# A change to a kernel

A Trainium2 kernel in Tile. Each change is traced through the code before it is run; then its result is given, and at the end why.

## The inputs

From the reference program:

~~~python
D_MODEL = 1024
BATCH = 1
SEQ = 512
DEPTH = 2
GRID_W = 64
CTX_LEN = 256
HEAD_DIM = 64
GROUP_WIDTH = D_MODEL // 4
MIX_WIDTH = 4 * GROUP_WIDTH
S5_WIDTH = GROUP_WIDTH
S5_CH = 16
S5_GROUPS = S5_WIDTH // S5_CH
S5_STATE = 64
NA_HEADS = GROUP_WIDTH // HEAD_DIM
NA_KR = 8
NA_KC = 16
GQA_Q_HEADS = GROUP_WIDTH // HEAD_DIM
GQA_KV_HEADS = max(GQA_Q_HEADS // 2, 1)
GQA_GROUP = GQA_Q_HEADS // GQA_KV_HEADS
GQA_BLOCK = 128
LRU_WIDTH = GROUP_WIDTH
LRU_BLOCKS = GROUP_WIDTH // HEAD_DIM
LRU_BLOCK_DIM = LRU_WIDTH // LRU_BLOCKS
LRU_CONV = 4
LRU_C = 8.0
D_FF = ((8 * D_MODEL // 3 + 127) // 128) * 128
FFN_RES = 0.5
ROPE_BASE = 10000.0
EPS = 1e-6
N_MOD = 9
IN_SPLITS = (S5_WIDTH,
             NA_HEADS * HEAD_DIM, NA_HEADS * HEAD_DIM, NA_HEADS * HEAD_DIM,
             GQA_Q_HEADS * HEAD_DIM, GQA_KV_HEADS * HEAD_DIM, GQA_KV_HEADS * HEAD_DIM,
             LRU_WIDTH, LRU_WIDTH)
IN_COLS = sum(IN_SPLITS)
~~~

The reference program's inputs, by name, type and shape:

~~~text
x: float32 [1, 512, 1024]
c: float32 [1, 1024]
ctx: float32 [1, 256, 1024]
c_ctx: float32 [1024]
w_ada: float32 [2, 1024, 9216]
b_ada: float32 [2, 9216]
g_ffn1: float32 [2, 1024]
w_ffn1_in: float32 [2, 1024, 5632]
w_ffn1_out: float32 [2, 2816, 1024]
g_mix: float32 [2, 1024]
w_in: float32 [2, 1024, 2048]
w_out: float32 [2, 1024, 1024]
s5_lambda_re: float32 [2, 2, 16, 64]
s5_lambda_im: float32 [2, 2, 16, 64]
s5_log_step: float32 [2, 2, 16]
s5_b_re: float32 [2, 2, 16, 64, 16]
s5_b_im: float32 [2, 2, 16, 64, 16]
s5_c_re: float32 [2, 2, 16, 16, 64]
s5_c_im: float32 [2, 2, 16, 16, 64]
s5_d: float32 [2, 256]
s5_w_glu: float32 [2, 256, 256]
na_rpb: float32 [2, 4, 15, 31]
gqa_q_norm: float32 [2, 64]
gqa_k_norm: float32 [2, 64]
lru_conv_w: float32 [2, 4, 256]
lru_conv_b: float32 [2, 256]
lru_w_a: float32 [2, 2, 4, 64, 64]
lru_b_a: float32 [2, 2, 256]
lru_w_x: float32 [2, 2, 4, 64, 64]
lru_b_x: float32 [2, 2, 256]
lru_lambda: float32 [2, 2, 256]
g_ffn2: float32 [2, 1024]
w_ffn2_in: float32 [2, 1024, 5632]
w_ffn2_out: float32 [2, 2816, 1024]
g_final: float32 [1024]
~~~

## The kernel

This version passes the check below. Parts that the changes do not touch are left out, as marked.

~~~python
import math
from contextlib import ExitStack, contextmanager
import numpy as np
import concourse.bass as bass
import concourse.tile as tile
from concourse import mybir
from concourse._compat import with_exitstack
F32 = mybir.dt.float32
F32R = mybir.dt.float32r
AF = mybir.ActivationFunctionType
ALU = mybir.AluOpType
P = 128
D = 1024
NT = D // P
TL = 512
TC = 256
TT = TL + TC
# ... lines 18 to 28 left out
class Net:
    def __init__(self, ctx, tc, A, out):
# ... lines 31 to 33 left out
        self.const = ent(tc.tile_pool(name="const", bufs=1))
        self.small = ent(tc.tile_pool(name="small", bufs=4))
        self.wraw = ent(tc.tile_pool(name="wraw", bufs=3))
        self.wb = ent(tc.tile_pool(name="wb", bufs=2))
        self.psb = ent(tc.tile_pool(name="psb", bufs=2, space=bass.MemoryType.PSUM))
        self.psm = ent(tc.tile_pool(name="psm", bufs=2, space=bass.MemoryType.PSUM))
        self.pool = ent(tc.tile_pool(name="p", bufs=1))
        self.dram = ent(tc.tile_pool(name="dram", bufs=1, space=bass.MemoryType.DRAM))
        self.uid = 0
    def t(self, tag, dt=F32):
        return self.pool.tile([P, TT + 2], dt, name=self.nm(tag), tag=tag, bufs=SLOTS[tag])
    def bank(self, name, tag="psm"):
        return self.psm.tile([P, 512], F32, name=self.nm(name), tag=tag)
    def nm(self, s):
        self.uid += 1
        return f"{s}_{self.uid}"
    def setup(self):
# ... lines 51 to 61 left out
        self.cos, self.sin = (c.tile([P, TL], F32, name=x) for x in ("cos", "sin"))
# ... lines 63 to 74 left out
        for i, f in enumerate(scale):
            f(0)
            for j in range(6 * i, 6 * i + 6):
                if j < 12:
                    raws[j // 6].append(self.load_rows(j % 6, j // 6))
# ... lines 80 to 111 left out
    def load_vectors(self, l, names=None):
        nc, A = self.nc, self.A
        pk = self.small.tile([P, TT], F32, name=self.nm("pack"), tag="sq", bufs=2)[:, :P]
        if l < 2:
            q = nc.scalar if l == 0 and names == self.FIRST else nc.sync
            r0 = n = 0 if names == self.FIRST else self.row0[self.ROWS[2][0]]
            for name, r in names:
                src = A[name][l]
                if len(src.shape) == 2:
# ... lines 121 to 123 left out
            if names == self.REST:
                for i, name in enumerate(("gqa_q_norm", "gqa_k_norm")):
                    for hh in range(2):
                        q.dma_start(pk[n - r0 + i:n - r0 + i + 1, hh * 64:hh * 64 + 64], A[name][l][None, :])
# ... lines 128 to 133 left out
        ps = self.bank("pv", "pst")
# ... lines 135 to 145 left out
        src = self.A["x"][0, t * P:(t + 1) * P, :] if t < 4 else self.A["ctx"][0, (t - 4) * P:(t - 3) * P, :]
        self.nc.sync.dma_start(raw[:, :512], src[:, b * 512:(b + 1) * 512])
        return raw
    def transpose_rows(self, raws):
        nc = self.nc
        self.h = []
        for j in range(NT):
# ... lines 153 to 157 left out
            (nc.vector.tensor_copy if j % 2 else nc.scalar.copy)(h[:, :TT], ps[:, :TT])
            self.h.append(h)
# ... lines 160 to 167 left out
    def ada_first(self, q0, groups, tags):
        nc = self.nc
        st, kg = {}, groups // 2
        def rows(k0, part=None):
            src = self.A["w_ada"][0, :, q0 * 512:q0 * 512 + 1024].rearrange("(k p) c -> p k c", p=P)
            for k in range(k0, k0 + 2) if part != 1 else ():
                for q in range(2):
                    st[k, q] = self.t(tags[2 * k + q])[:, :512]
                    nc.sync.dma_start(st[k, q], src[:, k, q * 512:(q + 1) * 512])
            if part == 0:
                return
            if k0 == 0:
                st["ps"] = self.bank("pa")
            ps = st["ps"]
            for k in range(k0, k0 + 2):
                for q in range(2):
                    o = 32 * (q * kg + k % kg)
                    nc.tensor.matmul(ps[o:o + 2, :], lhsT=self.s2[:, k, :], rhs=st[k, q], start=(k < kg), stop=(k >= NT - kg))
            if k0 + 2 == NT:
                done()
        def done():
            ps, arow = st["ps"], self.t("z")[:, :512]
            nc.vector.memset(arow, 0.0)
            for q in range(groups):
                nc.scalar.copy(arow[32 * q:32 * q + 2, :], ps[32 * q:32 * q + 2, :])
            pt = self.bank("pt", "pst")
            for b in range(4):
                nc.tensor.transpose(pt[:, b * P:(b + 1) * P], arow[:, b * P:(b + 1) * P], self.ident)
            src = pt.rearrange("p (b q g r) -> p g q b r", b=4, g=kg, q=4 // kg)[:, :, :2, :, 0:2]
            self.ada_add(0, 4 * q0, [src[:, g] for g in range(kg)])
        return [lambda part=None, k=k: rows(k, part) for k in range(0, NT, 2)]
    def ada_add(self, l, c, parts):
        n = parts[0].shape[1] * parts[0].shape[2]
        out = self.mods[l][:, c:c + n, :].rearrange("p (q b) r -> p q b r", b=parts[0].shape[2])
        bias = self.col(l, "b_ada", c, n).rearrange("p (q b) -> p q b", b=parts[0].shape[2]).unsqueeze(3).to_broadcast(list(out.shape))
        for i, x in enumerate(parts):
            self.nc.vector.tensor_tensor(out, x, out if i else bias, ALU.add)
    def ada_steps(self, l, q, ring=None):
        nc = self.nc
        acc = []
        def rows(k0):
            raw = (ring() if ring else self.wraw).tile([P, 4, 512], F32, name=self.nm("wa"), tag="wraw")
            nc.sync.dma_start(raw, self.A["w_ada"][l, k0 * P:(k0 + 4) * P, q * 512:(q + 1) * 512].rearrange("(k p) c -> p k c", p=P))
            for k in range(4):
                for r in range(2):
                    s = self.s2[:, k0 + k, r:r + 1]
                    if k0 + k == 0:
                        acc.append(self.small.tile([P, TT], F32, name=self.nm("acc"), tag="sq", bufs=2)[:, :512])
# ... lines 216 to 218 left out
            if k0:
                done()
        def done():
            ps, arow = self.bank("pa")[:, :256], self.t("z")[:, :256]
            for i in range(4):
                nc.tensor.matmul(ps[32 * i:32 * i + 32], lhsT=self.ones.to_broadcast([P, 32]), rhs=acc[i // 2][:, i % 2 * 256:i % 2 * 256 + 256],
                                 start=True, stop=True)
            nc.scalar.copy(arow, ps)
            pt = self.bank("pt", "pst")[:, :256]
            for b in range(2):
                nc.tensor.transpose(pt[:, b * P:(b + 1) * P], arow[:, b * P:(b + 1) * P], self.ident)
            self.ada_add(l, 4 * q, [pt.rearrange("p (b r h x) -> p h b r x", b=2, r=2, h=2)[:, :, :, :, 0]])
        return [lambda k=k: rows(k) for k in (0, 4)]
    def gain_scale(self, l, gname, mi):
        gs = self.small.tile([P, NT, 2], F32, name=self.nm("gs"), tag="gs", bufs=2)
# ... lines 234 to 236 left out
    def gate(self, l, mi, f):
        gt = self.small.tile([P, NT, 2], F32, name=self.nm("gt"), tag="gt", bufs=2)
        self.nc.vector.tensor_scalar_mul(gt, self.mods[l][:, 8 * mi:8 * mi + 8, :], f)
        return gt
    def segs(self, nt):
        return ((0, TL, 0),) if nt == TL else ((0, TL, 0), (TL, TT, 1))
    def hg_shift(self, j, l, mi):
        h, lo = self.hg[j]
        sh = self.mods[l][:, 8 * mi + j, :]
        self.nc.scalar.copy(h[:, 0:2], sh)
        self.nc.vector.tensor_sub(lo[:, 0:2], sh, h[:, 0:2].bitcast(F32))
    def hg_tile(self, j, l, mi, gs, nt):
# ... lines 249 to 252 left out
        self.hg.append((h, lo))
# ... lines 254 to 261 left out
    def sq_tile(self, j, nt, eng=None):
# ... lines 263 to 265 left out
        else:
            sq = self.small.tile([P, TT], F32, name=self.nm("sq"), tag="sq", bufs=2)
            nc.scalar.square(sq[:, :nt], self.h[j][:, :nt])
            (eng or nc.gpsimd).tensor_add(self.ssq[:, :nt], self.ssq[:, :nt], sq[:, :nt])
    def exp_small(self, pool, out, x):
        V, sh = self.nc.vector, list(out.shape)
        k, r, p = (pool.tile(sh, F32, name=self.nm(t), tag=t + str(sh[1]), bufs=1) for t in ("ex_k", "ex_r", "ex_p"))
        i = pool.tile(sh, mybir.dt.int32, name=self.nm("ex_i"), tag="ex_i" + str(sh[1]), bufs=1)
# ... lines 274 to 285 left out
    def rsqrt(self, r, src, scale):
        V, sh = self.nc.vector, list(r.shape)
        v, t = (self.small.tile([P, int(np.prod(sh[1:]))], F32, name=self.nm(x), tag=x + str(len(sh)), bufs=2) for x in ("rs_v", "rs_t"))
# ... lines 289 to 294 left out
        for _ in range(3):
# ... lines 296 to 298 left out
    def rms_factor(self, nt):
        nc = self.nc
        n = nt // P
        ps = self.bank("pr", "pst")
        for i in range(n):
            nc.tensor.matmul(ps[:, i:i + 1], lhsT=self.ssq[:, i * P:(i + 1) * P], rhs=self.ones, start=True, stop=True)
        r = self.small.tile([P, 8], F32, name=self.nm("r6"), tag="r6")
        self.rsqrt(r[:, :n], ps[:, :n], 1.0 / D)
        for b in range(0, n, 4):
            m = min(4, n - b)
            pb = self.bank("pb", "pst")
# ... lines 310 to 312 left out
            nc.scalar.copy(self.R[:, b * P:(b + m) * P], pb[:, :m * P])
    def wload(self, src, k0, kn, c0, cn=256, pool=None):
# ... lines 315 to 317 left out
    def wsplit(self, raw, kn, o):
# ... lines 319 to 321 left out
        nc.scalar.copy(hi[:, :kn], raw[:, :, o:o + P])
        nc.vector.tensor_sub(lo[:, :kn], raw[:, :, o:o + P], hi[:, :kn].bitcast(F32))
        return hi, lo
    def mm(self, chunks, w, xs, kn):
        nc = self.nc
        hi, lo = w
        for k in range(kn):
            xh, xl = xs(k)
            for i, (wt, xt) in enumerate(((hi, xl), (lo, xh), (hi, xh))):
                for dst, (a, b) in chunks:
                    nc.tensor.matmul(dst, lhsT=wt[:, k, :], rhs=xt[:, a:b], start=(k == 0 and i == 0),
# ... lines 333 to 336 left out
        ps = self.psb.tile([P, 1024], F32, name=self.nm("pi"), tag="psb")
# ... lines 338 to 341 left out
    def in_pair(self, wa, wb, nt, late):
        ps = [self.psb.tile([P, 1024], F32, name=self.nm("pi"), tag="psb") for _ in range(2)]
# ... lines 344 to 349 left out
    def ffn(self, l, w_in, w_out, gate, nt, finish, hooks=(), late=None, ring=None):
# ... lines 351 to 357 left out
        def ff_in(f):
# ... lines 359 to 365 left out
            else:
                pa = self.in_tile(self.wsplit(ra, NT, o), nt)
                if f == 0:
                    pb, pc = self.bank("pi"), self.bank("pi")
# ... lines 370 to 374 left out
            bc = self.small.tile([P, 2], F32, name=self.nm("bc"), tag="bc")
# ... lines 376 to 387 left out
            nc.scalar.copy(uh[:, :nt], tb[:, :nt])
# ... lines 389 to 392 left out
        for gi, fn in enumerate(FF):
# ... lines 394 to 406 left out
            for j in range(NT):
# ... lines 408 to 410 left out
                ps = self.psb.tile([P, 1024], F32, name=self.nm("po"), tag="psb")
                ch = tuple((ps[:, a:b], (a, b)) for a, b, _ in self.segs(nt))
# ... lines 413 to 424 left out
    def last_group(self, w_out, f0, fn, raw, ring, u, gate):
        self.tok = [[self.t("g")[:, :512] for _ in range(2)] for _ in range(4)]
        ws = []
        H = TL // 2
        for j in range(NT):
            if j and j % 2 == 0:
                raw = self.wload(w_out, f0, fn, j * P, pool=ring)
            ws.append(self.split_kept(raw, fn, j))
        for hf in range(2):
            c = slice(hf * H, hf * H + H)
            for j in range(NT):
                ps = self.bank("po")[:, :H] if j % 2 else self.psb.tile([P, 1024], F32, name=self.nm("po"), tag="psb")[:, :H]
# ... lines 437 to 445 left out
    def split_kept(self, raw, kn, j):
# ... lines 447 to 453 left out
        else:
            hi, lo = (self.t("g", F32R)[:, :kn * P].rearrange("p (k c) -> p k c", k=kn) for _ in range(2))
        src = raw[:, :, o:o + P]
        nc.scalar.copy(hi, src)
        nc.vector.tensor_sub(lo, src, hi.bitcast(F32))
        return hi, lo
    def final_tile(self, j, hf, c):
        nc, end = self.nc, j == NT - 1
        sq = self.ssq[:, c]
        if j:
            sq = self.small.tile([P, TT], F32, name=self.nm("sq"), tag="sq", bufs=2)[:, c]
        nc.scalar.square(sq, self.h[j][:, c])
        if j and not (end and hf):
            nc.gpsimd.tensor_add(self.ssq[:, c], self.ssq[:, c], sq)
        self.sq = sq
# ... lines 469 to 476 left out
        ps = self.bank("pf", "pst")
        for i in range(2):
            nc.tensor.transpose(ps[:, i * P:(i + 1) * P], hs[:, i * P:(i + 1) * P], self.ident)
        for i in range(2):
            (nc.scalar.copy if i or end or not hf else nc.vector.tensor_copy)(self.tok[2 * hf + i][j // 4][:, j % 4 * P:j % 4 * P + P],
                                                                    ps[:, i * P:(i + 1) * P])
    def sums(self, hf, c):
        nc = self.nc
        ps = self.bank("pr", "psm")
        for i in range(2):
            for k, t in enumerate((self.ssq[:, c], self.sq)[:hf + 1]):
                nc.tensor.matmul(ps[:, i:i + 1], lhsT=t[:, i * P:(i + 1) * P], rhs=self.ones, start=(k == 0), stop=(k == hf))
        self.r = self.small.tile([P, 8], F32, name=self.nm("r6"), tag="r6")
        self.rsqrt(self.r[:, :2], ps[:, :2], 1.0 / D)
    def final(self, hf):
        nc = self.nc
        for i in range(2):
            for b in range(2):
                t, o = self.tok[2 * hf + i][b], (2 * hf + i) * P
                if (i + b) % 2:
                    nc.scalar.activation(t, t, AF.Copy, scale=self.r[:, i:i + 1])
                else:
                    nc.vector.tensor_scalar_mul(t, t, self.r[:, i:i + 1])
                (nc.scalar if b and hf else nc.sync).dma_start(self.out[0, o:o + P, b * 512:(b + 1) * 512], t)
LOG2PI = 1.0 / (2.0 * math.pi)
PI_1 = 6.28125
PI_2 = 0.0019340515136718750
PI_3 = 2.0 * math.pi - PI_1 - PI_2
NC5 = 95
AHEAD = 2000
# ... lines 507 to 513 stand in the diff
class Mixer:
    def __init__(self, net, l, need_ctx):
        self.n, self.l, self.need_ctx = net, l, need_ctx
        self.nc, self.tc, self.A = net.nc, net.tc, net.A
        self.pin = net.tc.keep_in_program_order
        self.ntq = TT if need_ctx else TL
        self.Y = [None] * NT
        self.out = {}
        self.parts = {}
    def t(self, tag, dt=F32, w=TT):
        return self.n.t(tag, dt)[:, :w]
    def psb(self, name):
        return self.n.psb.tile([P, 1024], F32, name=self.n.nm(name), tag="psb")
    def small_t(self, w, tag, bufs=6):
        return self.n.small.tile([P, w], F32, name=self.n.nm(tag), tag=tag, bufs=bufs)
    def unit_t(self, tag, bufs=3):
        return self.X.tile([P, TT], F32, name=self.n.nm(tag), tag=tag, bufs=bufs)
    def run(self, w_in, w_out, gate, finish):
        n, nt = self.n, self.ntq
        self.w_in = w_in
        n.park()
        side = self.beside()
        for i, (jt, m, tag, way) in enumerate(self.TILES):
            if i % 2 == 0:
                with self.tc.high_priority(offset=AHEAD):
                    raw = n.wload(self.w_in, 0, NT, (jt - jt % 2) * P)
            with self.tc.high_priority(offset=AHEAD):
# ... lines 541 to 544 left out
        for _ in self.units:
# ... lines 546 to 548 left out
    def scratch(self, name):
        if hasattr(self, "X"):
            self.held.__exit__(None, None, None)
        if name:
            self.held = self.tc.tile_pool(name=self.n.nm(name), bufs=1, reuse_waits="tile")
# ... lines 554 to 557 left out
    def beside(self):
        self.scratch("x5")
        lru, s5 = self.lru(), self.s5()
        self.units = self.attention()
        step = lambda g, k=1: lambda: [next(g) for _ in range(k)]
        side = {1: [self.s5_in], 2: [step(lru), step(s5)], 3: [step(s5), step(lru)], 4: [step(s5), step(lru, 2)],
                5: [step(s5), step(lru)], 6: [step(s5), step(lru, 2)], 7: [step(s5), step(lru), self.gqa_norm],
                8: [step(s5), self.gqa_scale], 9: [step(s5), self.gqa_turn], 10: [step(s5), self.lru_gate],
                11: [lambda: self.scratch("pp"), step(self.units, FIRST_UNITS)]}
        for i in range(12, 15):
            side[i] = [step(self.units, UNITS[self.l])]
        return side
    def evac(self, ps, nt, tag, way):
        n, nc = self.n, self.nc
        with self.tc.high_priority(offset=AHEAD):
            bc = n.small.tile([P, 2], F32, name=n.nm("bc"), tag="bc")
            nc.vector.tensor_copy(bc, ps[:, 254:256])
            out = self.t(tag)
            if way:
                rows = lambda v: v[:, :TL].rearrange("p (r c) -> p r c", r=8)
                nc.vector.tensor_mul(by_columns(out[:, :TL], way), rows(ps[:, 256:256 + TL]), rows(n.R))
                if nt > TL:
                    nc.vector.tensor_mul(out[:, TL:nt], ps[:, 256 + TL:256 + nt], n.R[:, TL:nt])
# ... lines 581 to 585 left out
    def split(self, src, nt, tag="l", slow=False):
# ... lines 587 to 590 left out
        else:
            nc.scalar.copy(hi[:, :nt], src[:, :nt])
        (nc.gpsimd if slow else nc.vector).tensor_sub(lo[:, :nt], src[:, :nt], hi[:, :nt].bitcast(F32))
        return hi, lo
    def lru(self):
# ... lines 596 to 598 left out
        for gi, w in enumerate((A["lru_w_a"], A["lru_w_x"])):
# ... lines 600 to 604 left out
            wl.append(t)
        cl = self.small_t(12, "lcl", 1)
# ... lines 607 to 609 left out
        hb = self.small_t(8, "lhb", 1)
        for gi, bn in enumerate(("lru_b_a", "lru_b_x")):
            nc.vector.tensor_scalar_mul(hb[:, 4 * gi:4 * gi + 4], col(l, bn, 0, 4), 0.5)
        self.hl = []
        for ct in range(2):
# ... lines 615 to 618 left out
            for a, b, _ in n.segs(TT):
# ... lines 620 to 622 left out
            st = []
            for dr in range(2):
                k = dr * 2 + ct
                r, i = [], []
                for gi, out in enumerate((r, i)):
                    o = self.t("l")
                    for a, b, _ in n.segs(TT):
                        ps = n.bank("pl", "pst")[:, :b - a]
                        nc.tensor.matmul(ps, lhsT=wl[gi][:, k, :], rhs=xc[:, a:b], start=True, stop=True)
                        nc.scalar.activation(o[:, a:b], ps, AF.Tanh, scale=0.5, bias=hb[:, 4 * gi + k:4 * gi + k + 1])
                    out.append(o)
# ... lines 634 to 640 left out
                st.append((r, i, a, s))
                yield
            for r, i, a, s in st:
                nc.scalar.activation(r, r, AF.Sqrt, scale=0.25)
            for dr, (r, i, a, s) in enumerate(st):
                nc.gpsimd.tensor_mul(i, i, r)
                z = (lambda v: v) if dr == 0 else rev
                last = s[:, TT - 1:TT] if dr == 0 else s[:, TL:TL + 1]
                for c0, c1, init in ((TL, TT, 0.0), (0, TL, last)):
                    nc.vector.tensor_tensor_scan(z(s[:, c0:c1]), z(a[:, c0:c1]), z(i[:, c0:c1]), init, ALU.mult, ALU.add)
            h = st[0][3]
            nc.gpsimd.tensor_add(h[:, :self.ntq], h[:, :self.ntq], st[1][3][:, :self.ntq])
            self.hl.append(h)
# ... lines 654 to 656 left out
    def lru_gate(self):
        nc, nt = self.nc, self.ntq
        for ct in range(2):
# ... lines 660 to 662 left out
            self.Y[6 + ct] = y
    def softplus_neg(self, o, lam):
        nc, n = self.nc, self.n
        ab, y, z, z2, s = (self.small_t(4, x, 1) for x in ("sp_ab", "sp_y", "sp_z", "sp_z2", "sp_s"))
# ... lines 667 to 669 left out
        n.exp_small(n.small, y, ab)
        nc.vector.tensor_scalar_add(z, y, 2.0)
        nc.vector.reciprocal(z, z)
        nc.vector.tensor_mul(z, z, y)
        nc.vector.tensor_mul(z2, z, z)
        nc.vector.memset(s, 1.0 / 17.0)
        for k in (15, 13, 11, 9, 7, 5, 3, 1):
            nc.vector.tensor_mul(s, s, z2)
            nc.vector.tensor_scalar_add(s, s, 1.0 / k)
        nc.vector.tensor_mul(s, s, z)
        nc.vector.tensor_scalar_mul(s, s, 16.0)
        nc.vector.tensor_scalar(o, lam, -1.0, 0.0, ALU.mult, ALU.max)
        nc.vector.scalar_tensor_tensor(o, o, 8.0, s, ALU.mult, ALU.add)
    def scores(self, dst, q, k, a, b):
        kh, kl = k
        self.pin(self.nc.tensor.matmul(dst, lhsT=q, rhs=kl[:, a:b], start=True, stop=False))
        self.pin(self.nc.tensor.matmul(dst, lhsT=q, rhs=kh[:, a:b], start=False, stop=True))
    def softmax(self, p, s, acc, bias=None, r=-1.0):
        nc = self.nc
        mx = self.small_t(1, "mx")
        if bias is None:
            bias = self.n.zero.to_broadcast(list(s.shape))
        nc.vector.tensor_tensor_reduce(p, s, bias, r, 3.0e38, ALU.add, ALU.min, accum_out=mx)
        nc.scalar.activation(p, p, AF.Exp, bias=mx, scale=-1.0, accum_out=acc)
    def transposed(self, dst, blocks, scalar, then=lambda i: i):
        n, nc = self.n, self.nc
# ... lines 696 to 703 stand in the diff
            for i, f in enumerate(prep):
                at.setdefault(max(len(todo) - len(prep) + i, 0), []).append(f)
            todo += units
        m = len(todo)
        for i, k in enumerate(self.ORDER[:4]):
            at.setdefault(m - SPLIT_AT + i, []).append(lambda k=k: self.part(k))
        for i in range(m + LAGS[2]):
            for f in at.get(i, ()):
                f()
            if i == 0:
                yield
            if i == GLU_AT:
                self.s5_glu()
            for stage, lag in enumerate(LAGS):
                if 0 <= i - lag < m:
                    todo[i - lag][stage]()
            yield
    def group(self, units, done):
        st = {}
# ... lines 723 to 738 stand in the diff
                    st["o"] = self.n.bank("po")
# ... lines 740 to 751 stand in the diff
    def factors(self, sm, m):
        n, nc = self.n, self.nc
        rs = self.small_t(8, "rs", 2)
        nc.vector.reciprocal(rs[:, :m], sm[:, :m])
        ps = n.bank("py", "pst")
        for u in range(m):
            nc.tensor.matmul(self.part_of(ps, u), lhsT=rs[:, u:u + 1].to_broadcast([P, 64]), rhs=n.ident, start=True, stop=True)
        f = self.t("e", w=512)[:, :64 * m]
        nc.scalar.copy(f, ps[:, :64 * m])
        return f
    def ctx_units(self, qs, ks, vs, y, r=lambda qi, hh: -1.0):
        nc = self.nc
        units = []
        for u in range(4):
            qi, hh = u // 2, u % 2
            def score(acc, qi=qi, hh=hh):
                ps = self.psb("pc")
                self.scores(ps[:, :TC], qs(hh)[:, TL + qi * P:TL + (qi + 1) * P], ks(hh), TL, TT)
                p = self.unit_t("P")
# ... lines 771 to 777 stand in the diff
        self.nts = (self.ntq, self.ntq, TT)
        self.gq = self.small_t(1, "gq", 1)
        nc.vector.tensor_scalar_mul(self.gq, n.col(self.l, "qk", 0), -0.125)
        pn = n.bank("pn", "pst")
        r = n.small.tile([P, 3, 6, 2], F32, name=n.nm("rq"), tag="rq", bufs=1)
        for i, (src, m) in enumerate(zip(self.gts, self.nts)):
            sq = self.t("l")
            nc.scalar.square(sq[:, :m], src[:, :m])
            for b in range(m // P):
                o = i * 12 + b * 2
                nc.tensor.matmul(pn[:, o:o + 2], lhsT=sq[:, b * P:(b + 1) * P], rhs=n.bones, start=True, stop=True)
        for i, m in enumerate(self.nts):
            nb = m // P
            n.rsqrt(r[:, i, :nb], pn[:, i * 12:i * 12 + 2 * nb].rearrange("p (b h) -> p b h", h=2), 1.0 / 64)
        self.rq = r
        for src, m in zip(self.gts[:2], self.nts):
            nc.scalar.activation(src[:, :m], src[:, :m], AF.Copy, scale=self.gq)
        self.rx = self.t("l")
        nc.scalar.copy(self.rx[:, :TT].rearrange("p (b h c) -> p b h c", h=2, c=64),
                       r[:, 2].unsqueeze(3).to_broadcast([P, 6, 2, 64]))
        v = self.out[11]
        self.gv = self.t("l")
        for b in range(0, 6, 3):
            self.transposed(self.gv[:, b * P:(b + 3) * P], [v[:, i * P:(i + 1) * P] for i in range(b, b + 3)], 1)
    def gqa_scale(self):
        n, nc = self.n, self.nc
        src = self.gts[2]
        for a, b, _ in n.segs(TT):
            pb = n.bank("pb", "pst")
# ... lines 807 to 809 left out
    def gqa_turn(self):
        n, nc = self.n, self.nc
        for src in self.gts:
            pr = n.bank("pr", "pst")
            nc.tensor.matmul(pr, lhsT=n.perm, rhs=src[:, :TL], start=True, stop=True)
            tmp = self.t("l")
            nc.vector.tensor_mul(tmp[:, :TL], pr, n.sin)
            nc.gpsimd.tensor_mul(src[:, :TL], src[:, :TL], n.cos)
            nc.gpsimd.tensor_add(src[:, :TL], src[:, :TL], tmp[:, :TL])
    def stack_q(self, src, nt, scale=1.0, tag="g"):
        nc, out = self.nc, []
        for hh in range(2):
            a, b = 64 * hh, 64 - 64 * hh
# ... lines 823 to 826 left out
            out.append(q)
        return out
    def stack_k(self, src, hh, tag="g"):
        nc = self.nc
        a, b = 64 * hh, 64 - 64 * hh
        kh, kl = self.n.t(tag, F32R), self.n.t(tag, F32R)
        nc.scalar.copy(kh[a:a + 64, :TT], src[a:a + 64, :])
# ... lines 834 to 837 left out
    def stack_ks(self, src):
        nc = self.nc
        kh, kl, kh2, kl2 = (self.n.t("g", F32R) for _ in range(4))
        nc.scalar.copy(kh[:, :TT], src)
        nc.vector.tensor_sub(kl[:, :TT], src, kh[:, :TT].bitcast(F32))
        for k, k2 in ((kh, kh2), (kl, kl2)):
            for a in (0, 64):
                nc.gpsimd.dma_start(k2[a:a + 64, :TT], k[64:128, :TT])
            nc.gpsimd.dma_start(k[64:128, :TT], k[0:64, :TT])
        return (kh, kl), (kh2, kl2)
    def gqa(self, kv):
        n, nc, nt = self.n, self.nc, self.ntq
        keep = {}
        tag = "g" if kv else "e"
        def keys():
            keep["k"] = self.stack_k(self.gts[2], kv, tag)
            self.Y[4 + kv] = self.t("l")
        def queries():
            keep["q"] = self.stack_q(self.gts[kv], nt, tag=tag)
        def v(kt, hh=0):
            return self.gv[:, kt * P + kv * 64:kt * P + kv * 64 + 64]
        units = []
        for u in range(8):
            qi, hh = u // 2, u % 2
            def score(acc, qi=qi, hh=hh):
                ps = self.psb("ps")
                for a, b, _ in n.segs(TT):
                    self.scores(ps[:, a:b], keep["q"][hh][:, qi * P:(qi + 1) * P], keep["k"], a, b)
                p = self.unit_t("P")
# ... lines 867 to 873 stand in the diff
        return [keys, queries], todo
    W0 = (32, 24, 8, 0)
    MV = (2, 1, 1, 0)
    def na_gather(self, head):
        nc, d = self.nc, self.n.rpb
        g = self.t("e")
        rows = g[:, :384].rearrange("(c r) x -> r c x", r=8)
        for rq in range(8):
            src = bass.AP(d.tensor, d.offset + 64 + ((self.l * 4 + head) * 15 + 7 - rq) * 31 - 16, [[1, 16], [31, 8], [1, 48]])
            nc.sync.dma_start(rows[rq].rearrange("c (k m) -> c k m", k=8), src)
        return g[:, :384].rearrange("p (k m) -> p k m", k=8)
    def na_bias(self, gs, v):
        G = self.nc.gpsimd
        bt = [self.t("e", w=512) for _ in range(2)]
        m0 = (16, 8, 0)[v]
        for hh in range(2):
            G.memset(bt[hh][:, 256:512], 0.0)
            G.tensor_add(bt[hh][:, :256].rearrange("p (m k) -> p m k", k=8), gs[hh][:, :, m0:m0 + 32].rearrange("p k m -> p m k"),
                         self.mask[:, v * 256:v * 256 + 256].rearrange("p (m k) -> p m k", k=8))
        return bt
    def na(self, ht):
        n, nc, nt = self.n, self.nc, self.ntq
        keep = {}
        offs = [64 * i for i in range(7)] + [TL, TL + P]
        def bias():
            if ht == 0:
                self.mask = self.t("e")
                nc.sync.dma_start(self.mask, self.A["k_mask"].rearrange("p v k -> p (v k)"))
            keep["gs"] = [self.na_gather(2 * ht + hh) for hh in range(2)]
# ... lines 903 to 906 left out
        def values():
            v = self.out[6 + ht]
            keep["v"] = [self.t("l") for _ in range(2)]
            for i in range(3):
                self.transposed(keep["v"][i // 2][:, i % 2 * 384:i % 2 * 384 + 384], [v[:, o:o + P] for o in offs[3 * i:3 * i + 3]], i % 2)
        def v_at(i, hh):
            return keep["v"][i // 6][:, i % 6 * P + 64 * hh:i % 6 * P + 64 * hh + 64]
        units = []
        for u in range(8):
            qi, hh = u // 2, u % 2
            def score(acc, qi=qi, hh=hh):
                if qi != 2 and hh == 0:
                    keep["b"] = self.na_bias(keep["gs"], self.MV[qi])
                w = self.W0[qi] * 8
                ps = self.psb("ps")[:, :512]
                q = keep["q"][hh][:, qi * P:(qi + 1) * P]
                self.scores(ps[:, :256], q, keep["k"][hh], w, w + 256)
                self.scores(ps[:, 256:512], q, keep["k"][hh], TL, TT)
                p = self.unit_t("P")[:, :512]
                self.softmax(p, ps, acc, keep["b"][hh])
                return p
            units.append((score, 4, lambda i, qi=qi, hh=hh: v_at(self.W0[qi] // 8 + 2 * i if i < 2 else 5 + i, hh)))
        def y():
            if self.Y[2 + ht] is None:
                self.Y[2 + ht] = self.t("l")
            return self.Y[2 + ht]
        def done(o, r):
            nc.vector.tensor_mul(y()[:, :TL].rearrange("p (r c) -> p r c", r=8), by_columns(o, -1), by_columns(r, -1))
        todo = self.group(units, done)
        if self.need_ctx:
            todo = mixed(todo, self.ctx_units(lambda hh: keep["q"][hh], lambda hh: keep["k"][hh], lambda i, hh: v_at(7 + i, hh), y))
        return [bias, keys, queries, values], todo
    def s5_in(self):
        n, nc = self.n, self.nc
        self.ud = n.dram.tile([16, 16, 8, P], F32, name=n.nm("s5u"))
        for i in range(2):
            for hf in range(2):
                usc = self.t("z", w=512)
                v = [list(x) for x in usc.ap]
                for c0, a, b in ((32, 0, TL), (0, TL, TT), (96, TL, TT)):
                    out = bass.AP(usc.tensor, usc.offset + 3 * P + c0, [v[0], [1, (b - a) // 8], [-P, 4]])
                    nc.scalar.copy(out, self.out[i][:, a:b].rearrange("p (c s) -> p c s", s=8)[:, :, 4 * hf:4 * hf + 4])
                nc.sync.dma_start(self.ud[8 * i:8 * i + 8, :, 4 - 4 * hf:8 - 4 * hf].rearrange("g h s c -> (g h) (s c)"), usc)
    def s5(self):
# ... lines 951 to 954 left out
        def x(shape, tag, bufs):
            return X.tile(shape, F32, name=n.nm(tag), tag=tag, bufs=bufs)
        def first(pr):
            g0 = 2 * pr
            U, T = x([P, 2, P], "U", 2), x([P, 2, P], "T", 2)
            for g in range(2):
                nc.sync.dma_start(U[:, g, :], self.ud[g0 + g].rearrange("h s c -> s h c"))
            nc.sync.dma_start(T, co.td[:, g0:g0 + 2])
            Gs, Ws = [], []
            for d in range(2):
                W, tab = x([P, 2, 2, P], "W", 4), x([P, 2, 2 * NC5], "tab", 4)
                nc.sync.dma_start(W, co.wd[:, 8 * d + pr])
                nc.sync.dma_start(tab, co.tab[:, 8 * d + pr])
                C, S = tab[:, 0], tab[:, 1]
                px = n.bank("px")
                for g in range(2):
                    nc.tensor.matmul(px[:, g * NC5:(g + 1) * NC5], lhsT=W[:, 0, g], rhs=U[:, g, 33 * d:33 * d + NC5],
                                     start=True, stop=True)
                pv = px[:, :2 * NC5]
                tz = self.t("z")
                t1, t2, z = (tz[:, i * 2 * NC5:(i + 1) * 2 * NC5] for i in range(3))
                V.tensor_mul(t1, pv, C)
                V.tensor_mul(t2[0:64], pv[64:128], S[64:128])
                V.tensor_mul(t2[64:128], pv[0:64], S[0:64])
                V.tensor_add(t1, t1, t2)
                w = (lambda y: y) if d == 0 else rev
                for g in range(2):
                    c = slice(g * NC5, (g + 1) * NC5)
                    rho = co.rho[:, 16 * d + g0 + g:16 * d + g0 + g + 1].to_broadcast([P, NC5])
                    V.tensor_tensor_scan(w(z[:, c]), rho, w(t1[:, c]), 0.0, ALU.mult, ALU.add)
                V.tensor_mul(t2[0:64], z[64:128], S[64:128])
                V.tensor_mul(t2[64:128], z[0:64], S[0:64])
                G.tensor_mul(z, z, C)
                G.tensor_sub(z, z, t2)
                Gs.append(z)
                Ws.append(W)
            return g0, U, T, Gs, Ws
        def second(g0, U, T, Gs, Ws):
            py = n.bank("py")
            yv = py[:, :256].rearrange("p (g c) -> p g c", g=2)
            for g in range(2):
                gf, gr = (z[:, g * NC5:(g + 1) * NC5] for z in Gs)
                cf, cr = (W[:, 1, g] for W in Ws)
                nc.tensor.matmul(yv[:, g, 0:96], lhsT=T[:, g], rhs=U[:, g, 0:96], start=True, stop=False)
                nc.tensor.matmul(yv[:, g, 1:96], lhsT=cf, rhs=gf, start=False, stop=False)
                nc.tensor.matmul(yv[:, g, 32:96], lhsT=cr, rhs=gr[:, 0:64], start=False, stop=True)
                if self.need_ctx:
                    nc.tensor.matmul(yv[:, g, 96:127], lhsT=cr, rhs=gr[:, 64:95], start=True, stop=True)
            Y = x([P, 2, 96], "Y", 2)
            nc.scalar.copy(Y[:, :, 0:64], yv[:, :, 32:96])
            if self.need_ctx:
                nc.scalar.copy(Y[:, :, 64:96], yv[:, :, 0:32])
                V.tensor_add(Y[:, :, 64:95], Y[:, :, 64:95], yv[:, :, 96:127])
            for g in range(2):
                nc.sync.dma_start(self.yd[g0 + g].rearrange("h t c -> t h c")[:, :, :nch], Y[:, g, :nch])
        prev = None
        for pr in range(9):
            cur = first(pr) if pr < 8 else None
            if prev:
                with self.tc.high_priority(offset=-LAG):
                    second(*prev)
# ... lines 1016 to 1018 left out
    def s5_glu(self):
# ... lines 1020 to 1022 left out
        for i in range(2):
# ... lines 1024 to 1028 left out
            parts.append(self.split(z, nt))
            ys.append(z)
        raw = n.wload(self.A["s5_w_glu"][l], 0, 2, 0)
        for m in range(2):
            ps = self.psb("pg")
            n.mm(tuple((ps[:, a:b], (a, b)) for a, b, _ in n.segs(nt)), n.wsplit(raw, 2, m * P), lambda k: parts[k], 2)
            sg = self.t("l")
            nc.scalar.activation(sg[:, :nt], ps[:, :nt], AF.Tanh, scale=0.5)
            nc.gpsimd.tensor_scalar(sg[:, :nt], sg[:, :nt], 0.5, 0.5, ALU.mult, ALU.add)
            nc.gpsimd.tensor_mul(ys[m][:, :nt], ys[m][:, :nt], sg[:, :nt])
            self.Y[m] = ys[m]
    ORDER = (6, 7, 0, 1, 4, 5, 2, 3)
    def part(self, k):
        self.parts[k] = self.split(self.Y[k], self.ntq, "l" if k in (4, 5, 2) else "z", k in self.ORDER[:4])
    def out_proj(self, w_out, gate, finish):
        n, nt = self.n, self.ntq
        for k in self.ORDER[4:]:
            self.part(k)
        for j in range(NT):
            if j % 2 == 0:
                raw = n.wload(w_out, 0, NT, j * P)
            hi, lo = n.wsplit(raw, NT, (j % 2) * P)
            ps = self.psb("po")
            ch = tuple((ps[:, a:b], (a, b)) for a, b, _ in n.segs(nt))
            for c, k in enumerate(self.ORDER):
                xh, xl = self.parts[k]
                for i, (wt, xt) in enumerate(((hi, xl), (lo, xh), (hi, xh))):
                    for dst, (a, b) in ch:
                        self.nc.tensor.matmul(dst, lhsT=wt[:, k, :], rhs=xt[:, a:b], start=(c == 0 and i == 0),
                                              stop=(c == NT - 1 and i == 2))
            n.unpark(j, nt)
# ... lines 1060 to 1068 stand in the diff
    return bass.AP(ap.tensor, ap.offset + (cnt - 1) * st, [p, [-st, cnt]])
def by_columns(ap, way):
    st = [list(x) for x in ap.ap]
    return bass.AP(ap.tensor, ap.offset + (504 if way < 0 else 0), [st[0], [1, 8], [8 * way, 64]])
def tables():
    f = (10000.0 ** (-np.arange(16, dtype=np.float32) / np.float32(16))).astype(np.float32)
    t = np.arange(TL)
    ang = {}
    for nme, pos in (("r", t // 64), ("c", t % 64)):
        ang[nme] = (pos.astype(np.float32)[None, :] * f[:, None]).astype(np.float32)
    a64 = np.concatenate([ang["r"], ang["r"], ang["c"], ang["c"]])
    a = np.concatenate([a64, a64])
    perm = np.zeros((P, P), np.float32)
    for m in range(P):
        if m % 32 < 16:
            perm[m + 16, m] = -1.0
        else:
            perm[m - 16, m] = 1.0
    bones = np.zeros((P, 2), np.float32)
    bones[:64, 0] = 1.0
    bones[64:, 1] = 1.0
    mask = np.zeros((P, 3, 32, 8), np.float32)
    for v, (c0, w0) in enumerate(((0, 0), (16, 8), (48, 32))):
        for g in range(16):
            cs = min(max(c0 + 15 - g - 8, 0), 48)
            ck = w0 + np.arange(32)
# ... lines 1095 to 1107 left out
class S5Coef:
# ... lines 1109 to 1116 left out
    def steps(self):
        pool = lambda x: self.tc.tile_pool(name=self.n.nm(x), bufs=1, reuse_waits="tile")
        def first():
            self.pa, self.pw = pool("s5a"), pool("s5b")
            self.Z, self.W = self.pa.__enter__(), self.pw.__enter__()
            self.base()
        def second():
            self.tables()
            self.pw.__exit__(None, None, None)
            self.pw = pool("s5c")
            self.W = self.pw.__enter__()
# ... lines 1128 to 1131 left out
        st = [first, second, lambda: self.load(0)]
        for d in range(2):
            st.append(lambda d=d: self.bc(d))
            w = [lambda g=g: self.weights(g) for g in range(16 * d, 16 * d + 16, 2)]
            st += w[:5] + ([lambda: self.load(1)] if d == 0 else []) + w[5:]
        return st + [last]
    def s(self, tag, w=32):
        return self.W.tile([P, w], F32, name=self.n.nm(tag), tag=tag)
    def base(self):
# ... lines 1141 to 1149 left out
        for i, src in enumerate((A["s5_lambda_re"], A["s5_lambda_im"])):
# ... lines 1151 to 1155 left out
        ps = n.bank("pl")
# ... lines 1157 to 1218 left out
    def load(self, d):
        n, nc, A, l = self.n, self.nc, self.A, self.l
        self.B = [self.s("B0", 256), self.s("B1", 256)]
        for i, src in enumerate((A["s5_b_re"], A["s5_b_im"])):
# ... lines 1223 to 1231 left out
        for hf in range(2):
            for i, src in enumerate((A["s5_c_re"], A["s5_c_im"])):
# ... lines 1234 to 1236 left out
    def bc(self, d):
# ... lines 1238 to 1250 left out
        for hf in range(2):
            ps = n.bank("pc")
# ... lines 1253 to 1256 left out
    def tables(self):
# ... lines 1258 to 1277 left out
        for g in range(0, 16, 4):
            tb = [self.W.tile([P, 4, NC5], F32, name=n.nm(x), tag=x) for x in ("tbc", "tbs", "tbt")]
            C, S, T = tb
# ... lines 1281 to 1298 left out
            for d in range(2):
                k = 8 * d + g // 2
                for ri in range(2):
                    dst = self.tab[64 * ri:64 * ri + 64, k:k + 2]
                    hp = slice(64 * d, 64 * d + 64)
                    nc.gpsimd.dma_start(dst[:, :, 0, :], pair(C[hp]))
                    nc.gpsimd.dma_start(dst[:, :, 1, :], pair((S if ri else N)[hp]))
    def weights(self, g0):
# ... lines 1307 to 1314 left out
        T = t("wt")
# ... lines 1316 to 1325 left out
        ps = n.bank("pw")
        rows = W
        if d == 1:
            rows = t("wr")
            v = [list(x) for x in rows.ap]
            for i in range(2):
                nc.scalar.copy(bass.AP(rows.tensor, rows.offset + i * P + 112, [v[0], [-16, 8], [1, 16]]),
# ... lines 1333 to 1341 left out
        nc.scalar.copy(wt, ps[:, 0:256])
# ... lines 1343 to 1363 left out
def spread(hooks, steps, first=0):
    ends = [sum(FF[:i + 1]) - 1 for i in range(len(FF))]
    free = [f for f in range(first, NFF) if f not in ends]
    for i, s in enumerate(steps):
        hooks[free[i * len(free) // len(steps)]].append(s)
@with_exitstack
def body(ctx: ExitStack, tc: tile.TileContext, A, out):
# ... lines 1371 to 1373 left out
    for l in range(2):
        last = l == 1
        hooks = [[] for _ in range(NFF)]
        if l == 0:
            for i, f in enumerate([s for q in (4, 5) for s in n.ada_steps(0, q)]):
                hooks[1 + i].append(f)
# ... lines 1380 to 1382 left out
        for i, st in enumerate(n.s5c[l].steps()):
            hooks[S5_FIRST[i] if i < 3 else S5_AT + (i - 3) * S5_BY // 20].append(st)
        st = {}
        def fin(j, l=l, key="mix", gname="g_mix", m=3, nt=TT):
            if j == 0:
                st[key] = n.gain_scale(l, gname, m + 1)
            n.hg_tile(j, l, m, st[key], nt)
# ... lines 1390 to 1392 left out
        nt = TL if last else TT
# ... lines 1394 to 1396 left out
        hooks = [[] for _ in range(NFF)]
# ... lines 1398 to 1401 left out
        with tc.tile_pool(name=n.nm("ring"), bufs=3 if last else 2, reuse_waits="tile") as more:
            ring.append(more)
            n.ffn(l, A["w_ffn2_in"][l], A["w_ffn2_out"][l], lambda: n.gate(l, 8, 0.5), nt, end, hooks, ring=more if last else None)
# ... lines 1405 to 1410 left out
def kernel(**inputs):
# ... lines 1412 to 1417 left out
    for name, a in given.items():
        arrays[f"in_{name}_dram"] = a
        A[name] = nc.dram_tensor(f"in_{name}_dram", a.shape, mybir.dt.from_np(a.dtype), kind="ExternalInput").ap()
    out = nc.dram_tensor("out_0_dram", (1, TL, D), F32, kind="ExternalOutput").ap()
# ... lines 1422 to 1425 left out
~~~

## The check

Each version is built for the chip and then run in the instruction-level simulator with its race detector on. The run must end, and the outputs must be finite and agree with the reference within bounds. A version can fail by a data race, a semaphore race, a deadlock, NaN or inf, wrong values, a read of memory that it has not written, or a refusal by the build. The simulator fills memory that was never written with NaN and refuses most reads of bytes that still belong to an earlier tile. Tile gives a tile its slot at its first write; tiles of one tag take their slots in the order in which the code first writes them, while other ready work may be reordered; a deadlock over slots is found when the kernel is built.

## Change 1, to the kernel above

~~~diff
--- before.py
+++ after.py
@@ -507,7 +507,7 @@
 GLU_AT = 8
 UNITS = (3, 1)
 SPLIT_AT = 3
-MIX_AT = 2
+MIX_AT = 4
 FIRST_UNITS = 1
 LAG = 0
 LAGS = (0, 2, 3)
@@ -696,8 +696,10 @@
         ps = n.bank("pt", "pst")
         for i, blk in enumerate(blocks):
             then(nc.tensor.transpose(ps[:, i * P:(i + 1) * P], blk, n.ident))
-        w = len(blocks) * P
-        (nc.scalar.copy if scalar else nc.vector.tensor_copy)(dst, ps[:, :w])
+        src = ps[:, :len(blocks) * P]
+        if len(dst.shape) == 3:
+            src = src.rearrange("p (b c) -> p b c", c=P)
+        (nc.scalar.copy if scalar else nc.vector.tensor_copy)(dst, src)
     def attention(self):
         todo, at = [], {}
         for prep, units in [self.gqa(0), self.gqa(1), self.na(0), self.na(1)]:
@@ -723,16 +725,10 @@
         out = []
         m = len(units)
         for u, (score, blocks, vs) in enumerate(units):
-            def first(u=u, score=score):
-                if u == 0:
-                    st["sm"] = self.small_t(8, "sm", 3)
-                st[u] = score(st["sm"][:, u:u + 1])
             def second(u=u, blocks=blocks):
                 p = st[u]
                 pt = self.unit_t("PT", 4)
-                h = (blocks + 1) // 2 if blocks > 4 else blocks
-                for c, b in enumerate(range(0, blocks, h)):
-                    self.transposed(pt[:, b * P:(b + h) * P], [p[:, i * P:(i + 1) * P] for i in range(b, b + h)], (c + u) % 2, self.pin)
+                self.transposed(pt[:, :blocks * P], [p[:, i * P:(i + 1) * P] for i in range(blocks)], u % 2, self.pin)
                 st[u] = pt
             def third(u=u, blocks=blocks):
                 if u == 0:
@@ -740,12 +736,49 @@
                 if u % 2:
                     for i in range(blocks):
                         for hh in range(2):
-                            self.pin(self.nc.tensor.matmul(self.part_of(st["o"], u - 1 + hh), lhsT=units[u - 1 + hh][2](i),
-                                                           rhs=st[u - 1 + hh][:, i * P:(i + 1) * P], start=(i == 0), stop=(i == blocks - 1)))
+                            self.pv(self.part_of(st["o"], u - 1 + hh), units[u - 1 + hh][2](i), st[u - 1 + hh][:, i * P:(i + 1) * P],
+                                    i, blocks)
                 if u == m - 1:
                     done(st["o"], self.factors(st["sm"], m))
-            out.append((first, second, third))
+            out.append((self.scored(st, u, score), second, third))
         return out
+    def group4(self, units, done):
+        st = {}
+        out = []
+        m = len(units)
+        for k in range(m):
+            u = k // 4 * 4 + k % 2 * 2 + k % 4 // 2
+            q, hh = k % 2, k % 4 // 2
+            score, blocks, vs = units[u]
+            h = min(blocks, 3)
+            def second(u=u, q=q, hh=hh, blocks=blocks, h=h):
+                if q == 0:
+                    st["t", hh] = [self.unit_t("PT", 4) if hh == 0 else self.n.small.tile([P, TT], F32, name=self.n.nm("PT"), tag="sq", bufs=2)
+                                   for _ in range(0, blocks, h)]
+                for c, b in enumerate(range(0, blocks, h)):
+                    dst = st["t", hh][c][:, :2 * h * P].rearrange("p (b q c) -> p b q c", b=h, q=2)[:, :, q]
+                    self.transposed(dst, [st[u][:, i * P:(i + 1) * P] for i in range(b, b + h)], (c + u) % 2, self.pin)
+            def third(k=k, u=u, blocks=blocks, h=h):
+                if k == 0:
+                    st["o"] = self.n.bank("po")
+                if k % 4 == 3:
+                    o = (u - 3) // 2 * P
+                    for i in range(blocks):
+                        for hh in range(2):
+                            self.pv(st["o"][64 * hh:64 * hh + 64, o:o + 2 * P], units[hh][2](i),
+                                    st["t", hh][i // h][:, i % h * 2 * P:(i % h + 1) * 2 * P], i, blocks)
+                if k == m - 1:
+                    done(st["o"], self.factors(st["sm"], m))
+            out.append((self.scored(st, u, score), second, third))
+        return out
+    def scored(self, st, u, score):
+        def first():
+            if u == 0:
+                st["sm"] = self.small_t(8, "sm", 3)
+            st[u] = score(st["sm"][:, u:u + 1])
+        return first
+    def pv(self, dst, v, p, i, blocks):
+        self.pin(self.nc.tensor.matmul(dst, lhsT=v, rhs=p, start=(i == 0), stop=(i == blocks - 1)))
     def part_of(self, o, u):
         a, c = u % 2 * 64, u // 2 * P
         return o[a:a + 64, c:c + P]
@@ -771,7 +804,7 @@
                 self.softmax(p[:, :TC], ps[:, :TC], acc, r=r(qi, hh))
                 return p
             units.append((score, 2, lambda i, hh=hh: vs(i, hh)))
-        return self.group(units, lambda o, r: nc.vector.tensor_mul(y()[:, TL:TT], o[:, :TC], r[:, :TC]))
+        return self.group4(units, lambda o, r: nc.vector.tensor_mul(y()[:, TL:TT], o[:, :TC], r[:, :TC]))
     def gqa_norm(self):
         n, nc = self.n, self.nc
         self.gts = [self.out[k] for k in (8, 9, 10)]
@@ -867,7 +900,7 @@
                 self.softmax(p, ps[:, :TT], acc, r=self.rq[:, kv, qi, hh:hh + 1])
                 return p
             units.append((score, 6, v))
-        todo = self.group(units, lambda o, r: nc.vector.tensor_mul(self.Y[4 + kv][:, :TL], o, r))
+        todo = self.group4(units, lambda o, r: nc.vector.tensor_mul(self.Y[4 + kv][:, :TL], o, r))
         if self.need_ctx:
             todo = mixed(todo, self.ctx_units(lambda hh: keep["q"][hh], lambda hh: keep["k"], lambda i, hh: v(4 + i),
                                               lambda: self.Y[4 + kv], lambda qi, hh: self.rq[:, kv, 4 + qi, hh:hh + 1]))
@@ -1060,9 +1093,7 @@
             n.residual(j, ps, gate, nt)
             finish(j)
 def mixed(units, more):
-    for i in range(0, len(more), 2):
-        at = MIX_AT + 2 * i
-        units[at:at] = more[i:i + 2]
+    units[MIX_AT:MIX_AT] = more
     return units
 def rev(ap):
     (p, (st, cnt)) = [list(x) for x in ap.ap]
~~~

### Trace

1. Hunks in diff order.
- `MIX_AT` goes from 2 to 4.
- `transposed` views the PSUM source as `p b c` when `dst` has three dims (tag `pst`).
- `group` drops the two-part split in `second`; its `first` moves to `scored` and its matmul to `pv`.
- New `group4` uses tags `PT` (4 bufs) and `sq` (2 bufs), a `po` bank, and the dict keys `st["t", hh]`.
- `ctx_units` and `gqa` now return `group4(...)`.
- `mixed` inserts all four extra units at index 4 in one block.

2. `transposed`. With `blocks=6`, `h = min(6, 3) = 3`, so the source is `ps[:, :384]` seen as [128, 3, 128], within a 512-column bank. The destination is `[:, :2*3*128] = [:, :768]` split as b=3, q=2, c=128, then `[:, :, q]`, giving [128, 3, 128] with a step of 256 columns. Tiles are `[P, TT]`, and TT = 768, so it fits. With `blocks=2`, h=2: 256 columns in, [128, 2, 128] out of 512. Both `nc.scalar.copy` and `nc.vector.tensor_copy` may read PSUM and write SBUF. The 2-D callers (`gqa_norm`, NA `values`, `group`) take the old form with the same width. The shapes agree.

3. `group`, now left for NA only, whose units have 4 blocks. The old code gave `h = 4` and one pass with c=0, hence `(0+u)%2`; the new `u % 2` is identical. `scored` still takes `sm` at u==0, and unit 0 is first in its list. Equal to the former behaviour.

4. Index map in `group4`: `u = k//4*4 + k%2*2 + k%4//2`. For k = 0..7, u = 0, 2, 1, 3, 4, 6, 5, 7. Here q = 0,1,0,1,... and hh = 0,0,1,1,0,0,1,1. Unit u has `qi = u//2`, `hh = u%2`: k=1 gives u=2, qi=1, hh=0, which matches. At k=3, u=3, o=0; at k=7, u=7, o=(4//2)*128=256. Output columns o..o+255 hold qi and qi+1, as `part_of` would place them, and `factors` uses the same `part_of`. `units[hh][2](i)` picks the V block of the right head in `ctx_units`; in `gqa`, `v(kt, hh=0)` does not depend on hh. The layout is consistent.

5. Accumulation flags. `pv` interleaves hh=0 (partitions 0-63) and hh=1 (64-127) into one bank, each with `start=(i == 0)`. The Trainium skill's PSUM page says a starting matmul clears written bits, not data, over the bank in the quadrants it writes. The two heads use quadrants 0-1 and 2-3, so they do not disturb each other. At k=7 the start clears bits for columns 0-255 also, but that sum is complete and no longer accumulates. Harmless.

6. Slots when the context units are mixed in. The list is gqa k0-3, ctx k0-3, gqa k4-7. With LAGS (0, 2, 3), PT pairs are taken at i=2 (gqa), one at i=6 (ctx), two at i=10 (gqa). The i=2 pair's reader is the third of gqa k=3 at i=6, so slots are free by i=10. `sq`: two at i=4, one at i=8 (freed by the i=6 reader), two at i=12 (freed by the readers at i=6 and i=10). Every release precedes the next taking in program order, so the pinned PE order makes no cycle here.

7. Python state in that mixed list. Is `st["t", hh]` replaced before its reader takes it? The key ("t", 0) is set at gqa k=0's second (i=2) and again at gqa k=4's second, which is at list index 8, i=10. The reader, k=3's third, runs at i=6. The context group has its own `st` and only four units. Correct in this case.

8. Same question without the mix. `gqa` has `if self.need_ctx: todo = mixed(...)`; otherwise the eight units stand consecutively. The driver is:
`for stage, lag in enumerate(LAGS): if 0 <= i - lag < m: todo[i - lag][stage]()`.
For gqa(0), at i=6 stage 1 runs `todo[4]`'s `second`, and only then stage 2 runs `todo[3]`'s `third`. `todo[4]` is k=4, with q=0, hh=0, so its `second` executes `if q == 0: st["t", hh] = [...]` and binds two fresh PT tiles to ("t", 0). `todo[3]`'s `third` next has `k % 4 == 3` and looks up `st["t", hh][i // h]` at call time. For hh=0 it gets the fresh tiles of unit 4, not those of units 0 and 2.

9. What those fresh tiles hold at that point: k=4's second has written only the q=0 half of each block, columns 0-127, 256-383 and 512-639. The q=1 half is written by k=5's `second` at i=7, later in program order. The matmul's `rhs` for i=0 is `[:, 0:256]`, which includes the unwritten columns 128-255. Could the scheduler put k=5's copies first? They come later in the program than this read and overlap its bytes, so they are tracked as write-after-read and must follow it. The read therefore meets bytes of a slot newly given to this tile that the tile has not written. The hh=1 tiles are safe: ("t", 1) is rebound at k=6's second, i=8.

10. Is the unmixed path taken? `need_ctx` is a constructor argument whose call is in left-out lines. The code gives `self.ntq = TT if need_ctx else TL`, body has `last = l == 1` and `nt = TL if last else TT`, and only 512 tokens reach the output, so layer 1 is the layer without context queries. Both gqa(0) and gqa(1) there would meet the fault.

11. Remaining places. NA with context, mixed at 4: na seconds take PT at i=2..5, ctx at i=6 takes the slot released by na u=1's third at i=4; na u=4's second is at i=10. `group` keys by u, so no overwriting occurs. `po` banks: gqa and ctx hold two `psm` slots together, and the ctx one is released by its `done`. No other fault stands out.

12. Ranking. The key collision of step 8 is fixed at trace time and does not depend on schedule. It produces a read of half-written tiles ahead of any wrong value or NaN reaching the output. Layer 0 should run cleanly; the forecast is that the run stops in layer 1's first GQA group at the first `pv` matmul of hh=0, as a read of memory this tile has not written.

Verdict before the run: it reads memory that it has not written, or goes out of bounds (chance of passing: 4 in 100).

### Result

The version read memory that it had not written, or went out of bounds.

~~~text
RuntimeError: Attempt to read data for sbuf tensor PT_2994_21288 (id: 2322) accessed memory that's potentially conflicting with
  - tab_2898_20712 (line 989, id: 2256)
~~~

## Trying a fix

Step 8 found it, and step 9 its unwritten columns. `PT_2994_21288` (id 2322) is likely a tile of the rebound pair; its q=1 half still holds bytes of `tab_2898_20712` (id 2256, line 989), from the S5 scratch pool. Each batch of four units needs its own key.

~~~diff
--- before.py
+++ after.py
@@ -754,8 +754,8 @@
             def second(u=u, q=q, hh=hh, blocks=blocks, h=h):
                 if q == 0:
-                    st["t", hh] = [self.unit_t("PT", 4) if hh == 0 else self.n.small.tile([P, TT], F32, name=self.n.nm("PT"), tag="sq", bufs=2)
+                    st["t", u // 4, hh] = [self.unit_t("PT", 4) if hh == 0 else self.n.small.tile([P, TT], F32, name=self.n.nm("PT"), tag="sq", bufs=2)
                                    for _ in range(0, blocks, h)]
                 for c, b in enumerate(range(0, blocks, h)):
-                    dst = st["t", hh][c][:, :2 * h * P].rearrange("p (b q c) -> p b q c", b=h, q=2)[:, :, q]
+                    dst = st["t", u // 4, hh][c][:, :2 * h * P].rearrange("p (b q c) -> p b q c", b=h, q=2)[:, :, q]
                     self.transposed(dst, [st[u][:, i * P:(i + 1) * P] for i in range(b, b + h)], (c + u) % 2, self.pin)
             def third(k=k, u=u, blocks=blocks, h=h):
@@ -767,5 +767,5 @@
                         for hh in range(2):
                             self.pv(st["o"][64 * hh:64 * hh + 64, o:o + 2 * P], units[hh][2](i),
-                                    st["t", hh][i // h][:, i % h * 2 * P:(i % h + 1) * 2 * P], i, blocks)
+                                    st["t", u // 4, hh][i // h][:, i % h * 2 * P:(i % h + 1) * 2 * P], i, blocks)
                 if k == m - 1:
                     done(st["o"], self.factors(st["sm"], m))
~~~

Unit 3's `third` now finds the pair of units 0 and 2, and unit 7's the pair of units 4 and 6. No tile is added. Unmixed, `PT` pairs come at i=2, 6, 10 and 14 with readers at 6, 10, 14 and 18, so four slots suffice; the `sq` pairs of i=4 and 8 are read at 6 and 10, so two suffice. What remains is a clash over `sq` in left-out lines, or wrong values further on. Chance of passing: 90 in 100.

The patched version passed the check.

The pass confirms that separate keys per batch of four are enough: no wrong value, slot deadlock or `sq` clash followed. It does not show which layer failed, as the constructor call is in left-out lines. The patch cures the fault, which no chip run tested. It adds no tile, keeps the paired matmuls and gives up nothing. No other printed place shares the slip: `group` keys by `u`.

## Why change 1 failed

The code's own lookup rule decides the case: `third` reads `st` when the driver calls it, so it gets the newest binding of a key. The checker's refusal of bytes of an earlier tile made that visible. Before the change, `group` stored each tile under `st[u]`, which no other unit rebound. A chip would give wrong values, by the code: even the written columns hold unit 4's probabilities where unit 0's belong (not run).

The trace in hindsight. Steps 8 and 9 decided it, and both hold. Step 10 rested on a constructor call in left-out lines; the result fits it but does not name the layer. The message fits step 9: the unwritten bytes of the new tile still belonged to an earlier one. Step 7's claim that the mixed list is safe follows from the printed driver and `mixed`, but no passing run shows it alone, since the patched version alters the key in every use of `group4`. No second fault was named and none showed.

To carry over. When staged closures share a dict, check that no key is rebound before the last closure that needs its present value has looked it up; units that share a tile on purpose, such as 0 and 2 here, may share its key. With lags, a later group's early stage can rebind an entry before an earlier group's late stage looks it up, and list insertions in one configuration can hide this.
